# A change to a kernel

A Trainium2 kernel in raw Bass. Each change is traced through the code before it is run; then its result is given, and at the end why.

## The inputs

From the reference program:

~~~python
D_MODEL = 1024
BATCH = 1
SEQ = 512
DEPTH = 2
GRID_W = 64
CTX_LEN = 256
Q_BLOCK = 128
ROPE_BASE = 10000.0
LN_EPS = 1e-6
RMS_EPS = 1e-6
SUBLN_EPS = 1e-5
DA_HEADS = D_MODEL // 256
DA_DIM = 64
DA_VDIM = 2 * DA_DIM
MLA_HEADS = D_MODEL // 256
MLA_Q_RANK = D_MODEL // 4
MLA_KV_RANK = D_MODEL // 8
MLA_NOPE = 64
MLA_ROPE = 32
MLA_VDIM = 64
NA_HEADS = D_MODEL // 256
NA_DIM = 64
NA_KH = 8
NA_KW = 16
D_FF = 4 * D_MODEL
MIX_WIDTH = DA_HEADS * DA_VDIM + MLA_HEADS * MLA_VDIM + NA_HEADS * NA_DIM
IN_SIZES = (DA_HEADS * 2 * DA_DIM, DA_HEADS * 2 * DA_DIM, DA_HEADS * DA_VDIM,
            MLA_Q_RANK, MLA_KV_RANK, MLA_ROPE,
            NA_HEADS * NA_DIM, NA_HEADS * NA_DIM, NA_HEADS * NA_DIM)
IN_WIDTH = sum(IN_SIZES)
DN_ALPHA = (2.0 * DEPTH) ** 0.25
DN_BETA = (8.0 * DEPTH) ** -0.25
kernel_name = 'hybrid_parallel_head_dit_block'
_drawn_inputs = setup_inputs
def setup_inputs(seed: int = 0) -> dict:
    key = jax.random.key(seed)
    ks = jax.random.split(key, 24)
    def nrm(k, shape, s):
        return jax.random.normal(k, shape, jnp.float32) * s
    nl = DEPTH
    return {
        'x': nrm(ks[0], (BATCH, SEQ, D_MODEL), 1.0),
        'c': nrm(ks[1], (BATCH, D_MODEL), 1.0),
        'ctx': nrm(ks[2], (BATCH, CTX_LEN, D_MODEL), 1.0),
        'c_ctx': nrm(ks[3], (D_MODEL,), 1.0),
        'w_mod': nrm(ks[4], (nl, D_MODEL, 6 * D_MODEL), 0.5 * D_MODEL ** -0.5),
        'b_mod': nrm(ks[5], (nl, 6 * D_MODEL), 0.01),
        'w_in': nrm(ks[6], (nl, D_MODEL, IN_WIDTH), D_MODEL ** -0.5),
        'da_lam_q1': nrm(ks[7], (nl, DA_DIM), 0.1),
        'da_lam_k1': nrm(ks[8], (nl, DA_DIM), 0.1),
        'da_lam_q2': nrm(ks[9], (nl, DA_DIM), 0.1),
        'da_lam_k2': nrm(ks[10], (nl, DA_DIM), 0.1),
        'da_subln_g': 1.0 + nrm(ks[11], (nl, DA_VDIM), 0.01),
        'mla_q_norm_g': 1.0 + nrm(ks[12], (nl, MLA_Q_RANK), 0.01),
        'mla_w_uq': nrm(ks[13], (nl, MLA_Q_RANK, MLA_HEADS * (MLA_NOPE + MLA_ROPE)), MLA_Q_RANK ** -0.5),
        'mla_kv_norm_g': 1.0 + nrm(ks[14], (nl, MLA_KV_RANK), 0.01),
        'mla_w_ukv': nrm(ks[15], (nl, MLA_KV_RANK, MLA_HEADS * (MLA_NOPE + MLA_VDIM)), MLA_KV_RANK ** -0.5),
        'na_rpb': nrm(ks[16], (nl, NA_HEADS, 2 * NA_KH - 1, 2 * NA_KW - 1), 0.05),
        'w_out': nrm(ks[17], (nl, MIX_WIDTH, D_MODEL), DN_BETA * MIX_WIDTH ** -0.5),
        'ln1_g': 1.0 + nrm(ks[18], (nl, D_MODEL), 0.01),
        'ln1_b': nrm(ks[19], (nl, D_MODEL), 0.01),
        'w_ff1': nrm(ks[20], (nl, D_MODEL, D_FF), D_MODEL ** -0.5),
        'w_ff2': nrm(ks[21], (nl, D_FF, D_MODEL), DN_BETA * D_FF ** -0.5),
        'ln2_g': 1.0 + nrm(ks[22], (nl, D_MODEL), 0.01),
        'ln2_b': nrm(ks[23], (nl, D_MODEL), 0.01),
    }
def setup_inputs(seed=0):
    import zlib
    import numpy as np
    out = dict(_drawn_inputs(seed))
    spreads = {}
    factors = {'ctx': 3.088,
     'b_mod': 6.405,
     'da_lam_q1': 8.0,
     'da_lam_k1': 8.0,
     'da_lam_q2': 8.0,
     'da_lam_k2': 8.0,
     'da_subln_g': 8.0,
     'mla_q_norm_g': 8.0,
     'mla_w_uq': 7.913,
     'mla_kv_norm_g': 8.0,
     'mla_w_ukv': 3.166,
     'na_rpb': 64.0,
     'ln1_g': 4.079,
     'ln1_b': 4.091,
     'ln2_g': 3.907,
     'ln2_b': 4.03}
    for name, (base, spread) in spreads.items():
        noise = np.random.default_rng([zlib.crc32(name.encode()), seed]).standard_normal(out[name].shape)
        drawn = base * np.exp(spread * noise) if base else spread * noise
        out[name] = __import__('jax').numpy.asarray(drawn.astype(out[name].dtype))
    for name, factor in factors.items():
        out[name] = (out[name] * factor).astype(out[name].dtype)
    return out
~~~

## The kernel

This version passes the check below. Parts that the changes do not touch are left out, as marked.

~~~python
from contextlib import ExitStack
import numpy as np
import concourse.bass as bass
from concourse import mybir
P = 128
F32 = mybir.dt.float32
F32R = mybir.dt.float32r
ALU = mybir.AluOpType
ACT = mybir.ActivationFunctionType
AX = mybir.AxisListType
D = 1024
DEPTH = 2
GRID_W = 64
# ... lines 14 to 17 left out
LT = SEQ // P
NT = TOK // P
KT = D // P
HEADS = 4
HD = 64
DA_V = 2 * HD
ROPE = 32
MQ = HD + ROPE
Q_RANK, KV_RANK = D // 4, D // 8
# ... lines 27 to 32 left out
ALPHA = (2.0 * DEPTH) ** 0.25
# ... lines 34 to 38 left out
UW = 256
# ... lines 40 to 49 left out
WMOD_UNITS = 6 * D // UW
MR = 3
WM_FIRST = 2 * D // UW
V_BMOD, V_G1, V_B1, V_G2, V_B2, V_QN, V_KN, V_C, V_CC, V_ROWS = 0, 48, 56, 64, 72, 80, 82, 83, 91, 99
SHIFT1, SCALE1, GATE1, SHIFT2, SCALE2, GATE2 = (8 * i for i in range(6))
# ... lines 55 to 65 left out
        first = 0 if width == HD else HD
# ... lines 67 to 86 left out
def build(nc, A, out):
    ctx = ExitStack()
    with ctx:
        def sb(name, shape, dt=F32):
            return ctx.enter_context(nc.sbuf_tensor(name, shape, dt))
        def sem(name):
            return ctx.enter_context(nc.semaphore(name))
# ... lines 94 to 98 left out
        hid_hi = sb("hid_hi", [P, FG, TOK], F32R)
        hid_lo = sb("hid_lo", [P, FG, TOK], F32R)
# ... lines 101 to 107 stand in the diff
        mod_a = [[sb(f"mod_a{l}{w}", [P, KT, 2]) for w in range(2)] for l in range(DEPTH)]
        mod_b = [[sb(f"mod_b{l}{w}", [P, KT, 2]) for w in range(2)] for l in range(DEPTH)]
        silu = sb("silu", [P, 2, KT])
        silu_tmp = sb("silu_tmp", [P, 2, KT])
# ... lines 112 to 118 stand in the diff
        rms_inv = sb("rms_inv", [P, 2 * NT])
        neg_half = sb("neg_half", [P, 2 * NT])
        def ar(c, *dims, parts=P):
            n = int(np.prod(dims))
            v = arena[0:parts, c:c + n]
            if len(dims) == 2:
                v = v.rearrange("p (a b) -> p a b", b=dims[1])
            if len(dims) == 3:
                v = v.rearrange("p (a b c) -> p a b c", b=dims[1], c=dims[2])
            return v
# ... lines 129 to 134 stand in the diff
        da_p, da_pt, da_y = ar(9216, 2, 2, TOK), ar(12288, 2, TOK), ar(13824, 2, 512)
        da_o, da_junk = ar(14848, 2, 128), ar(15104, 128)
# ... lines 137 to 150 left out
        gate_row = ar(16384, 2, D)
        psum = ctx.enter_context(nc.psum_tensor("psum", [P, 8 * 512], F32))
        def bank(b, n=512, parts=P, at=0):
# ... lines 154 to 160 stand in the diff
        w_hi_ready, w_lo_ready = sem("w_hi_ready"), sem("w_lo_ready")
        const_landed, ident_landed, lamv_landed, pad_landed = (sem(n) for n in ("const_landed", "ident_landed", "lamv_landed", "pad_landed"))
# ... lines 163 to 171 stand in the diff
        pool_step = sem("pool_step")
# ... lines 173 to 176 left out
            def at(self, n):
                return self.sem, self.base + n
# ... lines 179 to 190 left out
        def ln_signals(l, w, turned):
# ... lines 192 to 194 left out
            return signals("ln", loaded=16 * T * (1 - w), gain_landed=64 if final else 32 if res else 0, res_gained=res, res_ready=res,
                           variance=T, rstd=T, stats=T, normed=T, turned=n, h_act=n, h_dve=n, hi=n, lo=n,
                           gate_landed=16 * (2 if T == NT else 1), stored=16 * T * w, out_gained=T * final, out_ready=T * final)
        X0 = signals("ln", turned=NT, h_act=NT, h_dve=NT, hi=NT, lo=NT)
        x_first_landed = sem("x_first_landed")
# ... lines 200 to 205 stand in the diff
        IN, ML, AT, YT, OP, LN, FF, BIAS = [], [], [], [], [], [], [], []
# ... lines 207 to 232 left out
        def in_unit(l, u):
            return l * N_UNITS + u
# ... lines 235 to 238 left out
        ITEMS = [[(qt, h) for qt in range(T_Q[l]) for h in range(HEADS)] for l in range(DEPTH)]
        block = ctx.enter_context(nc.Block())
        @block.sync
        def _(sp):
# ... lines 243 to 246 left out
            def projection(l, u):
                g = in_unit(l, u)
                if u < N_IN:
                    c, n = IN_UNITS[u]
                    src = A["w_in"][l, :, c:c + n]
                else:
# ... lines 253 to 270 stand in the diff
                wmod(n)
            for i in range(8):
                wmod(WM_FIRST + MR + i)
                if i % 2:
# ... lines 275 to 280 stand in the diff
                projection(l, N_IN)
# ... lines 282 to 289 stand in the diff
                with sp.Fori(0, GROUPS) as i:
# ... lines 291 to 300 left out
        def _(pool):
# ... lines 302 to 314 left out
            for l in range(DEPTH):
                for i, name in enumerate(("da_lam_q1", "da_lam_k1", "da_lam_q2", "da_lam_k2")):
                    pool.dma_start(lamv[:, 4 * l + i, :], A[name][l].partition_broadcast(P)).then_inc(lamv_landed, 16)
                pool.dma_start(subln[l][:, :], A["da_subln_g"][l].partition_broadcast(P)).then_inc(lamv_landed, 16)
                pool.dma_start(pad[0:HEADS * 15, l, 48:79], A["na_rpb"][l].rearrange("h y x -> (h y) x")).then_inc(pad_landed, 16)
            pool.wait_ge(pad_landed, 16 * DEPTH)
            for l in range(DEPTH):
                dst = skew_dram[l].rearrange("r (q x) -> r q x", x=129)[:, :, 0:P]
# ... lines 323 to 339 stand in the diff
                    pool.dma_start(y_dram[qt][:, off:off + width], y[:, qt % 2, :]).then_inc((s["y_stored0"], s["y_stored1"])[qt % 2].sem, 16)
                for i, q in enumerate((s["y_stored0"], s["y_stored1"])):
                    pool.wait_ge(*q.at(16 * len(range(i, T_Q[l], 2))))
            def gain_rows(s, l, w):
                pool.dma_start(gain_row[:, 0, :], A["ln1_g" if w == 0 else "ln2_g"][l].partition_broadcast(P)).then_inc(s["gain_landed"].sem, 16)
                pool.dma_start(gain_row[:, 1, :], A["ln1_b" if w == 0 else "ln2_b"][l].partition_broadcast(P)).then_inc(s["gain_landed"].sem, 16)
# ... lines 346 to 353 stand in the diff
                pool.tensor_tensor(x_res[:, t, :], x_res[:, t, :], gain_row[:, 1, :], ALU.add).then_inc(s["res_ready"].sem, 1)
            def spreads(s, l):
                for t in range(T_Q[l]):
                    st = ln_st[:, t, :]
# ... lines 358 to 361 left out
            for l in range(DEPTH):
                fence(pool, l, "inA")
                pool.dma_start(cos64, A["k_cos64"]).then_inc(IN[l][0]["tables"].sem, 16)
                pool.dma_start(sin64, A["k_sin64"]).then_inc(IN[l][0]["tables"].sem, 16)
                end()
                fence(pool, l, "atA")
# ... lines 368 to 381 stand in the diff
                    for h in range(HEADS):
                        r = h * 15 + 1 - rr
                        src = skew_dram[l, r:r + 14, 63:63 + GRID_W * P].rearrange("j (q k) -> q j k", k=P)[:, :, 0:GRID_W]
                        dst = na_bias[rr * GRID_W:(rr + 1) * GRID_W, h, :].rearrange("p (j k) -> p j k", k=GRID_W)
# ... lines 386 to 392 left out
                store_y(l, 2, 768, 256, na_y)
# ... lines 394 to 399 stand in the diff
# ... lines 400 to 403 left out
# ... lines 404 to 411 stand in the diff
# ... lines 412 to 441 left out
        def _(act):
            def end():
                act.drain().then_inc(act_phase, 1)
            def split(u):
                if isinstance(u, int) and u >= DEPTH * N_UNITS:
                    return
                split_at(u % 2, u // 2)
# ... lines 449 to 459 left out
                i.then_inc(s["h_act"].sem, 1)
                act.wait_ge(*s["h_act"].at(t + 1))
                act.wait_ge(*s["h_dve"].at(t + 1))
                act.activation(xt_hi[:, :, t * P:(t + 1) * P], h[:, t % 2, :].rearrange("p (k n) -> p k n", n=P), ACT.Copy).then_inc(s["hi"].sem, 1)
# ... lines 464 to 488 left out
            def beside(l, g, parts, n):
                s = IN[l][g] if parts else None
                for h in halves_beside(parts, len(ITEMS[l]), n):
# ... lines 492 to 499 left out
                    else:
                        w = IN_UNITS[u][1]
                        dst = ml_rows[:, i, 0:w] if u == 6 else ml_rows[:, i, Q_RANK:Q_RANK + w] if u == 7 else na_v[:, i, :]
                        act.activation(dst, bank(7, w), ACT.Copy).then_inc(s["part_copied"].sem, 1)
                    if h // 2 + 1 == len(parts) or parts[h // 2 + 1][1] != u:
                        split(in_unit(l, u + 2))
# ... lines 506 to 515 stand in the diff
                    for m in range(nmaps):
                        act.wait_ge(*s["negmax"].at(n * nmaps + m + 1))
                        b = 2 * m if nmaps == 2 else 2 * (n % 2)
                        if g == 2 and qt < LT:
                            act.activation(p[:, n % 2, 0, 0:SEQ], p[:, n % 2, 0, 0:SEQ], ACT.Exp, bias=st[:, 0:1], accum_out=st[:, 2:3])
                            act.activation(p[:, n % 2, 0, SEQ:TOK], bank(b + 1, CTX), ACT.Exp, bias=st[:, 0:1],
                                           accum_out=st[:, 3:4]).then_inc(s["probs"].sem, 1)
                        else:
                            act.activation(p[:, n % 2, m, 0:nk], bank(b, nk), ACT.Exp, bias=st[:, m:m + 1],
                                           accum_out=st[:, 2 + m:3 + m]).then_inc(s["probs"].sem, 1)
                def turned_copy(n):
                    nk = TOK if items[n][0] < LT else CTX
                    act.wait_ge(*s["turned"].at(n + 1))
# ... lines 529 to 547 stand in the diff
            for l in range(DEPTH):
# ... lines 549 to 552 left out
                for i in range(8):
                    dst = da_q[:, i, :] if i < HEADS else da_k[:, i - HEADS, :]
                    in_tile(s, i, 2 * (i % 2), P, da_raw, dst, HD ** -0.5 if i < HEADS else 1.0, i >= HEADS or q_ctx)
                    if i % 2:
                        split(in_unit(l, i // 2 + 2))
# ... lines 558 to 564 stand in the diff
                attention(l, 0, 2, da_p, da_pt, ML_PARTS[T])
# ... lines 566 to 573 stand in the diff
# ... lines 574 to 587 left out
                    act.activation(ml_v[:, t, :], bank(6 + t % 2, 256), ACT.Copy).then_inc(m["v_copied"].sem, 1)
# ... lines 589 to 597 left out
# ... lines 598 to 605 stand in the diff
# ... lines 606 to 659 left out
        def _(dve):
# ... lines 661 to 663 left out
            def link(ins):
                steps[0] += 1
                ins.then_inc(dve_step, 1)
                dve.wait_ge(dve_step, steps[0])
            def split(u):
                if isinstance(u, int) and u >= DEPTH * N_UNITS:
                    return
                split_at(u, u % 2)
# ... lines 672 to 680 stand in the diff
                link(dve.tensor_scalar(a[:, :, :], modv[l][:, sc:sc + KT, :], 1.0, None, ALU.add))
                if w == 0 and l == 0:
                    dve.tensor_copy(b[:, :, :], modv[l][:, sh:sh + KT, :]).then_inc(modv_ready, 1)
                    dve.wait_ge(modv_ready, 1)
                    return
                v, g0, b0 = (vec[l], V_G1, V_B1) if w == 1 else (vec[l - 1], V_G2, V_B2)
                link(dve.tensor_tensor(b[:, :, :], a[:, :, :], v[:, b0:b0 + KT].unsqueeze(2).broadcast_to([P, KT, 2]), ALU.mult))
                link(dve.tensor_tensor(b[:, :, :], b[:, :, :], modv[l][:, sh:sh + KT, :], ALU.add))
                link(dve.tensor_tensor(a[:, :, :], a[:, :, :], v[:, g0:g0 + KT].unsqueeze(2).broadcast_to([P, KT, 2]), ALU.mult))
# ... lines 690 to 697 left out
                i.then_inc(s["h_dve"].sem, 1)
# ... lines 699 to 702 left out
                                  xt_hi[:, :, tk].bitcast(F32), ALU.subtract).then_inc(s["lo"].sem, 1)
            dve.memset(rms_st[:, :], 1.0)
            dve.wait_ge(vec_turned, 1)
            dve.tensor_copy(vec[0][:, :], bank(4, V_ROWS)).then_inc(vec_ready, 1)
            dve.wait_ge(silu_exp, 1)
# ... lines 708 to 717 stand in the diff
# ... lines 718 to 741 left out
                dve.tensor_tensor(dst, tmp[r, 0, :], tmp[r, 1, :], ALU.add).then_inc(s["done"].sem, 1)
            def beside(l, parts, n):
                for h in halves_beside(parts, len(ITEMS[l]), n):
                    if h % 2 and (h // 2 + 1 == len(parts) or parts[h // 2 + 1][1] != parts[h // 2][1]):
                        split(in_unit(l, parts[h // 2][1] + 2))
            def attention(l, g, nmaps, p, y, dv, bias, parts):
                s = AT[l][g]
                items = ITEMS[l]
# ... lines 750 to 756 stand in the diff
                        if bias is not None and qt < LT:
                            if n >= 2:
                                dve.wait_ge(*s["turned"].at(n - 1))
                            j = (6 - 2 * qt) * GRID_W
                            dve.tensor_tensor_reduce(p[:, n % 2, 0, 0:SEQ], bank(b, SEQ), bias[:, h, j:j + SEQ], 1.0, 3.0 * MASKED,
                                                     ALU.add, ALU.max, st[:, 8:9])
                            link(dve.tensor_reduce(st[:, 9:10], bank(b + 1, CTX), AX.X, ALU.max))
                            dve.tensor_scalar(st[:, 0:1], st[:, 8:9], st[:, 9:10], -1.0, ALU.max, ALU.mult).then_inc(s["negmax"].sem, 1)
                        else:
                            dve.tensor_reduce(st[:, m:m + 1], bank(b, nk), AX.X, ALU.max, negate=True).then_inc(s["negmax"].sem, 1)
# ... lines 767 to 773 stand in the diff
                    dve.scalar_tensor_tensor(out=p[:, n % 2, 0, 0:nk], in0=p[:, n % 2, 1, 0:nk], scalar=st[:, 5:6],
# ... lines 775 to 781 stand in the diff
                    if bias is not None and qt < LT:
                        link(dve.tensor_tensor(st[:, 2:3], st[:, 2:3], st[:, 3:4], ALU.add))
# ... lines 784 to 795 left out
                    dve.tensor_scalar(st[:, 8:9], st[:, 7:8], SUBLN_EPS, None, ALU.add).then_inc(s["mean_square"].sem, 1)
                def sub_norm(n):
                    qt, h = items[n]
# ... lines 799 to 825 stand in the diff
# ... lines 826 to 828 left out
                dve.tensor_scalar(rms_eps[:, :], rms_st[:, :], RMS_EPS, None, ALU.add).then_inc(m["mean_squares"].sem, 1)
# ... lines 830 to 842 left out
            for l in range(DEPTH):
# ... lines 844 to 847 left out
# ... lines 848 to 861 stand in the diff
                end()
# ... lines 863 to 868 stand in the diff
                dve.wait_ge(*s["rot"].at(HEADS + 1))
                dve.wait_ge(*s["done"].at(HEADS))
# ... lines 871 to 873 left out
                dve.tensor_tensor(ml_t[r, 0, :], ml_t[r, 0, :], ml_t[r, 1, :], ALU.add).then_inc(s["done"].sem, 1)
# ... lines 875 to 878 left out
# ... lines 879 to 889 stand in the diff
                    dve.wait_ge(*YT[l]["hi"].at(t + 1))
# ... lines 891 to 896 stand in the diff
                dve.wait_ge(*s["gate_landed"].at(16 * (2 if T == NT else 1)))
# ... lines 898 to 1003 left out
        def _(pe):
            def end():
                pe.drain().then_inc(pe_phase, 1)
            def products(outs, lhs, rhs, start=True, stop=True):
                ks = lhs[0]
                for i, k in enumerate(ks):
                    l_hi, l_lo = lhs[1](k)
                    for n, (a, half) in enumerate(((l_hi, 0), (l_hi, 1), (l_lo, 0))):
                        for c, o in enumerate(outs):
                            ins = pe.matmul(o, a, rhs(k, c)[half], start=start and i == 0 and n == 0,
                                            stop=stop and i == len(ks) - 1 and n == 2)
# ... lines 1015 to 1032 stand in the diff
            pe.wait_ge(silu_ready, 1)
            for n in range(WM_FIRST):
                wmod_unit(n)
# ... lines 1036 to 1041 stand in the diff
            end()
# ... lines 1043 to 1052 left out
            def row_tile(slot, t, width, o):
                wh, wl = w_view(w_hi, slot, width), w_view(w_lo, slot, width)
                return products([o], (range(KT), lambda k: xt(k, t * P, P)), lambda k, c: (wh[:, k, :], wl[:, k, :]))
# ... lines 1056 to 1076 left out
            def attention(l, g, nmaps, q, k, v, p, pt, dv, parts):
# ... lines 1078 to 1081 left out
                def scores(n):
                    qt, h = items[n]
                    k0, nk = keys(qt)
                    for m in range(nmaps):
                        if nmaps == 2:
                            b = 2 * m
                            if n >= 1:
                                pe.wait_ge(*s["probs"].at(2 * (n - 1) + m + 1))
                        else:
                            b = 2 * (n % 2)
                            if n >= 2:
                                pe.wait_ge(*s["probs"].at(n - 1))
                        for c in range(0, nk, 512):
                            w = min(512, nk - c)
                            ins = pe.matmul(bank(b, w, at=c), q(h, m)[:, qt * P:(qt + 1) * P], k(h, m)[:, k0 + c:k0 + c + w], start=True, stop=True)
                        ins.then_inc(s["scores"].sem, 1)
# ... lines 1098 to 1105 left out
                def values(n):
                    qt, h = items[n]
                    k0, nk = keys(qt)
                    pe.wait_ge(*s["turned_copied"].at(n + 1))
                    if n >= 1:
                        pe.wait_ge(*s["mean_square" if nmaps == 2 else "y"].at(n))
                    for c in range(nk // P):
                        ins = pe.matmul(bank(6, dv), pt[:, n % 2, c * P:(c + 1) * P], v[:, k0 // P + c, h * dv:(h + 1) * dv],
                                        start=c == 0, stop=c == nk // P - 1)
                    ins.then_inc(s["mixed_values"].sem, 1)
                scores(0)
# ... lines 1117 to 1122 stand in the diff
                            scores(n + 1)
                        turn_probs(n)
# ... lines 1125 to 1138 stand in the diff
                s = IN[l][0]
# ... lines 1140 to 1156 left out
                for n in range(2 * NT):
# ... lines 1158 to 1168 stand in the diff
                fence(pe, l, "atA")
                attention(l, 0, 2, lambda h, m: da_q[m * HD:(m + 1) * HD, h, :], lambda h, m: da_k[m * HD:(m + 1) * HD, h, :],
                          da_v, da_p, da_pt, DA_V, ML_PARTS[T])
                end()
# ... lines 1173 to 1179 stand in the diff
                        pe.wait_ge(*m["evacuated"].at(t - 1))
# ... lines 1181 to 1203 left out
                for h in range(HEADS):
# ... lines 1205 to 1208 left out
                    for c, (c0, w) in enumerate(chunks(l, True)):
                        ins = pe.matmul(bank(2 * (h % 2) + c, w, HD), ml_wkv[:, h * P:h * P + HD], ml_ckv[:, c0:c0 + w], start=True, stop=True)
                    ins.then_inc(s["tile"].sem, 1)
# ... lines 1212 to 1219 stand in the diff
                    pe.matmul(bank(6 + t % 2, 256), ml_ckv[:, t * P:(t + 1) * P], wv, start=True, stop=True).then_inc(m["v_ready"].sem, 1)
# ... lines 1221 to 1225 left out
                attention(l, 2, 1, lambda h, m: na_q[(h % 2) * HD:(h % 2 + 1) * HD, h // 2, :],
# ... lines 1227 to 1237 stand in the diff
                for u in range(N_OUT):
# ... lines 1239 to 1302 left out
~~~

## The check

Each version is built for the chip and then run in the instruction-level simulator with its race detector on. The run must end, and the outputs must be finite and agree with the reference within bounds. A version can fail by a data race, a semaphore race, a deadlock, NaN or inf, wrong values, a read of memory that it has not written, or a refusal by the build. The simulator fills memory that was never written with NaN and refuses most reads of bytes that still belong to an earlier tile.

## Change 1, to the kernel above

~~~diff
--- before.py
+++ after.py
@@ -101,7 +101,7 @@
         arena = sb("arena", [P, 20480])
         rot64, rot32 = sb("rot64", [P, P]), sb("rot32", [MQ, MQ])
         ident = sb("ident", [P, P])
-        gate_t = sb("gate_t", [96, P])
+        mod_rows = sb("mod_rows", [96, P])
         mask = sb("mask", [P, GRID_W])
         vec = [sb(f"vec{l}", [P, V_ROWS]) for l in range(DEPTH)]
         modv = [sb(f"modv{l}", [P, 48, 2]) for l in range(DEPTH)]
@@ -112,7 +112,7 @@
         neg_lam = [sb(f"neg_lam{l}", [P, 1]) for l in range(DEPTH)]
         lam_tmp = sb("lam_tmp", [P, 4])
         subln = [sb(f"subln{l}", [P, DA_V]) for l in range(DEPTH)]
-        att_st = sb("att_st", [P, 4, 12])
+        att_st = sb("att_st", [P, 6, 12])
         ln_st = sb("ln_st", [P, NT, 17])
         rms_st = sb("rms_st", [P, 2 * NT])
         rms_eps = sb("rms_eps", [P, 2 * NT])
@@ -129,6 +129,7 @@
         x_first, h32_first = ar(0, NT, D), ar(10240, 2, D)
         vrow, lamv, pad, lam_junk = ar(6144, DEPTH, P), ar(6400, 4 * DEPTH, HD), ar(6912, DEPTH, P), ar(7168, HD)
         wm_rings = [ar(12288, MR, KT, UW), ar(3584, MR, KT, UW)]
+        mod_row = [[ar(c, D, parts=2) for c in cs] for cs in ((18432, 19456), (9728, 19456))]
         da_q, da_k, da_v = ar(0, HEADS, TOK), ar(3072, HEADS, TOK), ar(6144, NT, HEADS * DA_V)
         da_raw, da_t = ar(9216, 2, SEQ), ar(10240, 2, SEQ)
         cos64, sin64 = ar(11264, SEQ), ar(11776, SEQ)
@@ -154,7 +155,7 @@
             return psum[0:parts, b * 512 + at:b * 512 + at + n]
         y_dram = nc.dram_tensor("y_scratch", [NT, P, D], F32).ap()
         x_dram = nc.dram_tensor("x_scratch", [NT, P, D], F32).ap()
-        gate_dram = nc.dram_tensor("gate_scratch", [DEPTH, 48, 2, P], F32).ap()
+        mod_dram = nc.dram_tensor("mod_scratch", [DEPTH, 2, 6 * D], F32).ap()
         skew_dram = nc.dram_tensor("skew_scratch", [DEPTH, HEADS * 15, SKEW], F32).ap()
         pe_phase, act_phase, dve_phase, pool_phase = (sem(n) for n in ("pe_phase", "act_phase", "dve_phase", "pool_phase"))
         raw_landed = [sem("raw_landed0"), sem("raw_landed1")]
@@ -163,9 +164,10 @@
         vrow_landed = [sem("vrow_landed0"), sem("vrow_landed1")]
         wm_landed = [sem(f"wm_landed{i}") for i in range(MR)]
         wm_used = sem("wm_used")
-        pad_zeroed, skew_written, gate_written = sem("pad_zeroed"), sem("skew_written"), sem("gate_written")
+        pad_zeroed, skew_written = sem("pad_zeroed"), sem("skew_written")
+        b_landed, row_added, mod_stored = [sem("b_landed0"), sem("b_landed1")], sem("row_added"), sem("mod_stored")
         vec_turned, silu_exp, silu_ready, vec_ready = sem("vec_turned"), sem("silu_exp"), sem("silu_ready"), sem("vec_ready")
-        modv_ready, gate_turned, gate_copied = sem("modv_ready"), sem("gate_turned"), sem("gate_copied")
+        modv_ready, mod_rows_landed, mod_turned = sem("modv_ready"), sem("mod_rows_landed"), sem("mod_turned")
         lam_dot, lam_exp = sem("lam_dot"), sem("lam_exp")
         dve_step = sem("dve_step")
         act_step = sem("act_step")
@@ -200,6 +202,10 @@
         ML_PARTS = {T: [("rows", 6, t) for t in range(T)] + [("rows", 7, t) for t in range(NT)] for T in set(T_Q)}
         NA_PARTS = {T: [("features", u, i, c, n) for u in (8, 9) for i in range(2) for c, n in ((0, SEQ), (SEQ, CTX))
                         if u == 9 or c == 0 or T == NT] + [("rows", 10, t) for t in range(NT)] for T in set(T_Q)}
+        VU = D // UW
+        def wmod_bank(n):
+            return 7 if n >= WMOD_UNITS else 6 + n % 2
+        MOD_COLUMNS = [(0, 0, 16), (0, 16, 48), (1, 0, 48)]
         def halves_beside(parts, items, n):
             h = 2 * len(parts)
             return range(n * h // items, (n + 1) * h // items)
@@ -253,18 +259,36 @@
                     c, n = (u - N_IN) * UW, UW
                     src = A["w_out"][l, :, c:c + n]
                 load(g, w_view(w_raw, g, n), src.rearrange("(k p) n -> p k n", p=P)).then_inc(raw_landed[g % 2], 16)
+            def b_row(v):
+                l, m = v // 6, v % 6
+                if v >= 2:
+                    sp.wait_ge(mod_stored, 16 * (v - 1))
+                sp.dma_start(mod_row[l][v % 2], A["b_mod"][l, m * D:(m + 1) * D].partition_broadcast(2)).then_inc(b_landed[v % 2], 16)
+            def store_row(v):
+                l, m = v // 6, v % 6
+                sp.wait_ge(row_added, VU * (v + 1))
+                if v:
+                    sp.wait_ge(mod_stored, 16 * v)
+                sp.dma_start(mod_dram[l][:, m * D:(m + 1) * D], mod_row[l][v % 2]).then_inc(mod_stored, 16)
             def wmod(n):
                 l, m = n // WMOD_UNITS, n % WMOD_UNITS
+                if n % VU == 0 and m >= 2 * VU:
+                    b_row(n // VU)
+                if n % VU == VU - 1 and m >= 2 * VU - 1 and n != WM_FIRST + VU - 1:
+                    store_row(n // VU - 1)
                 if n >= MR:
                     sp.wait_ge(wm_used, n - MR + 1)
                 sp.dma_start(wm_rings[l][:, n % MR, :, :], A["w_mod"][l, :, m * UW:(m + 1) * UW].rearrange("(k p) n -> p k n", p=P))\
                     .then_inc(wm_landed[n % MR], 16)
+            b_row(0)
+            b_row(1)
             for n in range(MR):
                 wmod(n)
             projection(0, 0)
             projection(0, 1)
             for n in range(MR, WM_FIRST):
                 wmod(n)
+            store_row(1)
             projection(0, 2)
             projection(0, 3)
             for n in range(WM_FIRST, WM_FIRST + MR):
@@ -275,6 +299,7 @@
                     projection(0, 4 + i // 2)
             for i in range(WM_FIRST + MR + 8, WMOD_UNITS):
                 wmod(i)
+            store_row(5)
             for l in range(DEPTH):
                 for u in range(8 if l == 0 else 0, N_IN):
                     projection(l, u)
@@ -282,8 +307,11 @@
                 projection(l, N_IN + 1)
                 if l == 0:
                     fence(sp, 0, "atC")
+                    b_row(6)
+                    b_row(7)
                     for n in range(WMOD_UNITS, 2 * WMOD_UNITS):
                         wmod(n)
+                    store_row(11)
                 for u in range(N_IN + 2, N_IN + N_OUT):
                     projection(l, u)
                 u0 = in_unit(l, N_IN + N_OUT)
@@ -323,17 +351,20 @@
                 src = pad[0:HEADS * 15, l, :].unsqueeze(1).broadcast_to([HEADS * 15, GRID_W, P])
                 pool.dma_start(dst, src).then_inc(skew_written, 16)
             pool.wait_ge(skew_written, 16 * DEPTH)
+            def load_mod_rows(i):
+                l, first, last = MOD_COLUMNS[i]
+                pool.wait_ge(mod_stored, 16 * (6 * l + last // KT))
+                for strm in range(2):
+                    pool.dma_start(mod_rows[strm * (last - first):(strm + 1) * (last - first), :],
+                                   mod_dram[l, strm, first * P:last * P].rearrange("(n p) -> n p", p=P)).then_inc(mod_rows_landed, 16)
+            load_mod_rows(0)
             end()
-            def store_gates(l):
-                pool.wait_ge(gate_copied, l + 1)
-                pool.dma_start(gate_dram[l].rearrange("n s p -> (n s) p"), gate_t[:, :]).then_inc(gate_written, 16)
-                pool.wait_ge(gate_written, 16 * (l + 1))
             def store_y(l, g, off, width, y):
                 s = AT[l][g]
                 for qt in range(T_Q[l]):
                     if g == 0:
                         for n in range(HEADS * qt, HEADS * (qt + 1)):
-                            st = att_st[:, n % 4, :]
+                            st = att_st[:, n % 6, :]
                             pool.wait_ge(*s["mean_square"].at(n + 1))
                             pool.tensor_tensor(st[:, 9:10], st[:, 8:9], neg_half[:, 0:1], ALU.pow).then_inc(s["rms"].sem, 1)
                     pool.wait_ge(*s["y"].at(HEADS * (qt + 1)))
@@ -346,8 +377,8 @@
             def gate_rows(s, l, w):
                 gate = GATE1 if w == 0 else GATE2
                 for strm in range(2 if T_Q[l] == NT else 1):
-                    pool.dma_start(gate_row[:, strm, :].rearrange("p (k n) -> p k n", n=P),
-                                   gate_dram[l, gate:gate + KT, strm, :].partition_broadcast(P)).then_inc(s["gate_landed"].sem, 16)
+                    pool.dma_start(gate_row[:, strm, :],
+                                   mod_dram[l, strm, gate * P:gate * P + D].partition_broadcast(P)).then_inc(s["gate_landed"].sem, 16)
             def residual(s, t, src):
                 pool.tensor_tensor(x_res[:, t, :], src[:, t, :], gain_row[:, 0, :], ALU.mult).then_inc(s["res_gained"].sem, 1)
                 pool.wait_ge(*s["res_gained"].at(t + 1))
@@ -368,14 +399,14 @@
                 store_y(l, 0, 0, 512, da_y)
                 end()
                 fence(pool, l, "inB")
+                if l == 0:
+                    load_mod_rows(1)
                 pool.dma_start(ml_wq[:, :, :], A["mla_w_uq"][l].rearrange("(k p) n -> p k n", p=P)).then_inc(ML[l]["weights"].sem, 16)
                 pool.dma_start(ml_wkv[:, :], A["mla_w_ukv"][l]).then_inc(ML[l]["weights"].sem, 16)
                 pool.dma_start(cos32, A["k_cos32"]).then_inc(IN[l][1]["tables"].sem, 16)
                 pool.dma_start(sin32, A["k_sin32"]).then_inc(IN[l][1]["tables"].sem, 16)
                 pool.wait_ge(*ML[l]["mean_squares"].at(1))
                 pool.tensor_tensor(rms_inv[:, :], rms_eps[:, :], neg_half[:, :], ALU.pow).then_inc(ML[l]["rms"].sem, 1)
-                if l == 0:
-                    store_gates(0)
                 end()
                 fence(pool, l, "atB")
                 for rr in range(2):
@@ -394,6 +425,8 @@
                 end()
                 fence(pool, l, "yT")
                 s = LN[l][0]
+                if l == 0:
+                    load_mod_rows(2)
                 for t in range(T_Q[l]):
                     if t >= 2:
                         pool.wait_ge(*YT[l]["turned"].at(t - 1))
@@ -404,8 +437,6 @@
                 for t in range(T_Q[l]):
                     src = x_dram[t] if l else A["x"][0, t * P:(t + 1) * P, :] if t < LT else A["ctx"][0, (t - LT) * P:(t - LT + 1) * P, :]
                     pool.dma_start(x_res[:, t, :], src).then_inc(s["loaded"].sem, 16)
-                if l == 0:
-                    store_gates(1)
                 end()
                 fence(pool, l, "out")
                 if l:
@@ -506,10 +537,9 @@
             def attention(l, g, nmaps, p, pt, parts):
                 s = AT[l][g]
                 items = ITEMS[l]
-                lead = 1 if nmaps == 2 else 2
                 def exps(n):
                     qt, h = items[n]
-                    st = att_st[:, n % 4, :]
+                    st = att_st[:, n % 6, :]
                     nk = TOK if qt < LT else CTX
                     if n >= 2:
                         act.wait_ge(*s["turned"].at(n - 1))
@@ -529,19 +559,17 @@
                     if n >= 2:
                         act.wait_ge(*s["mixed_values"].at(n - 1))
                     act.activation(pt[:, n % 2, 0:nk], bank(4, nk), ACT.Copy).then_inc(s["turned_copied"].sem, 1)
+                lead = 1 if nmaps == 2 else 2
                 for n in range(lead):
                     exps(n)
                 if lead == 2:
                     turned_copy(0)
                 for n in range(len(items)):
+                    if n + lead < len(items):
+                        exps(n + lead)
                     if n + lead - 1 < len(items):
                         turned_copy(n + lead - 1)
-                    if n + lead < len(items):
-                        exps(n + lead)
                     beside(l, g + 1, parts, n)
-            def gate_copy(l):
-                act.wait_ge(gate_turned, l + 1)
-                act.activation(gate_t[:, :], bank(7, P, 96), ACT.Copy).then_inc(gate_copied, 1)
             def norm(s, t):
                 act.wait_ge(*s["stats"].at(t + 1))
                 act.activation(acc[:, t, :], acc[:, t, :], ACT.Identity, bias=ln_st[:, t, 16:17], scale=ln_st[:, t, 15:16]).then_inc(s["normed"].sem, 1)
@@ -558,7 +586,7 @@
                 for u in range(2):
                     for t in range(NT):
                         act.wait_ge(*s["v"].at(u * NT + t + 1))
-                        act.activation(da_v[:, t, u * UW:(u + 1) * UW], bank(6 - 2 * (t % 2), UW), ACT.Copy).then_inc(s["v_copied"].sem, 1)
+                        act.activation(da_v[:, t, u * UW:(u + 1) * UW], bank(4 + t % 2, UW), ACT.Copy).then_inc(s["v_copied"].sem, 1)
                     split(in_unit(l, 4 + u + 2))
                 end()
                 fence(act, l, "atA")
@@ -566,8 +594,6 @@
                 end()
                 fence(act, l, "inB")
                 s, m = IN[l][1], ML[l]
-                if l == 0:
-                    gate_copy(0)
                 for t in range(NT):
                     act.wait_ge(*m["turned"].at(t + 1))
                     b = 4 + t % 2
@@ -598,8 +624,6 @@
                 attention(l, 2, 1, na_p, na_pt, [])
                 end()
                 fence(act, l, "yT")
-                if l == 0:
-                    gate_copy(1)
                 for t in range(T):
                     act.wait_ge(*YT[l]["turned"].at(t + 1))
                     act.activation(xt_hi[:, :, t * P:(t + 1) * P], bank(2 * (t % 2), D).rearrange("p (k n) -> p k n", n=P), ACT.Copy).then_inc(YT[l]["hi"].sem, 1)
@@ -672,9 +696,17 @@
             def split_at(u, slot):
                 dve.wait_ge(w_hi_ready, u + 1)
                 dve.tensor_tensor(w_lo[:, slot, :], w_raw[:, slot, :], w_hi[:, slot, :].bitcast(F32), ALU.subtract).then_inc(w_lo_ready, 1)
-            def modulation(l, first, last):
-                link(dve.tensor_tensor(modv[l][:, first:last, :], bank(7, 2 * (last - first), at=2 * first).rearrange("p (n s) -> p n s", s=2),
-                                       vec[l][:, V_BMOD + first:V_BMOD + last].unsqueeze(2).broadcast_to([P, last - first, 2]), ALU.add))
+            def add_row(n):
+                l, v = n // WMOD_UNITS, n // VU
+                dve.wait_ge(wm_used, n + 1)
+                if n % VU == 0:
+                    dve.wait_ge(b_landed[v % 2], 16 * (v // 2 + 1))
+                dst = mod_row[l][v % 2][:, n % VU * UW:(n % VU + 1) * UW]
+                dve.tensor_tensor(dst, bank(wmod_bank(n), UW, 2), dst, ALU.add).then_inc(row_added, 1)
+            def modulation(i, b):
+                l, first, last = MOD_COLUMNS[i]
+                dve.wait_ge(mod_turned, i + 1)
+                link(dve.tensor_copy(modv[l][:, first:last, :], bank(b, 2 * (last - first)).rearrange("p (s n) -> p n s", s=2)))
             def factors(l, w):
                 sh, sc = (SHIFT1, SCALE1) if w == 0 else (SHIFT2, SCALE2)
                 a, b = mod_a[l][w], mod_b[l][w]
@@ -708,10 +740,11 @@
             link(dve.tensor_scalar(silu_tmp[:, :, :], silu_tmp[:, :, :], 1.0, None, ALU.add))
             link(dve.reciprocal(silu_tmp[:, :, :], silu_tmp[:, :, :]))
             dve.tensor_tensor(silu[:, :, :], vec[0][:, V_C:V_ROWS].rearrange("p (s k) -> p s k", k=KT), silu_tmp[:, :, :], ALU.mult).then_inc(silu_ready, 1)
-            split(0)
-            split(1)
-            dve.wait_ge(wm_used, WM_FIRST)
-            modulation(0, 0, SCALE1 + KT)
+            for n in range(WM_FIRST):
+                add_row(n)
+                if n in (3, 5):
+                    split(n // 2 - 1)
+            modulation(0, 6)
             factors(0, 0)
             for t in range(NT):
                 modulated(X0, t, 0, 0, h32_first)
@@ -750,7 +783,7 @@
                 def maxima(n):
                     qt, h = items[n]
                     nk = TOK if qt < LT else CTX
-                    st = att_st[:, n % 4, :]
+                    st = att_st[:, n % 6, :]
                     for m in range(nmaps):
                         dve.wait_ge(*s["scores"].at(n * nmaps + m + 1))
                         b = 2 * m if nmaps == 2 else 2 * (n % 2)
@@ -767,7 +800,7 @@
                 def mix(n):
                     qt, h = items[n]
                     nk = TOK if qt < LT else CTX
-                    st = att_st[:, n % 4, :]
+                    st = att_st[:, n % 6, :]
                     dve.wait_ge(*s["probs"].at(2 * n + 2))
                     link(dve.reciprocal(st[:, 4:5], st[:, 3:4]))
                     link(dve.tensor_scalar(st[:, 5:6], st[:, 2:3], st[:, 4:5], neg_lam[l][:, 0:1], ALU.mult, ALU.mult))
@@ -775,7 +808,7 @@
                                              in1=p[:, n % 2, 0, 0:nk], op0=ALU.mult, op1=ALU.add).then_inc(s["mixed"].sem, 1)
                 def finish(n):
                     qt, h = items[n]
-                    st = att_st[:, n % 4, :]
+                    st = att_st[:, n % 6, :]
                     o = bank(6, dv)
                     dst = y[:, qt % 2, h * dv:(h + 1) * dv]
                     dve.wait_ge(*s["probs"].at((n + 1) * nmaps))
@@ -799,27 +832,32 @@
                     dve.wait_ge(*s["rms"].at(n + 1))
                     if h == 0 and qt >= 2:
                         dve.wait_ge(*(s["y_stored0"], s["y_stored1"])[qt % 2].at(16 * (qt // 2)))
-                    dve.scalar_tensor_tensor(out=y[:, qt % 2, h * dv:(h + 1) * dv], in0=da_o[:, n % 2, :], scalar=att_st[:, n % 4, 9:10],
+                    dve.scalar_tensor_tensor(out=y[:, qt % 2, h * dv:(h + 1) * dv], in0=da_o[:, n % 2, :], scalar=att_st[:, n % 6, 9:10],
                                              in1=subln[l][:, :], op0=ALU.mult, op1=ALU.mult).then_inc(s["y"].sem, 1)
                 if nmaps == 2:
                     maxima(0)
-                    for n in range(len(items)):
-                        mix(n)
+                    for n in range(len(items) + 1):
+                        if n < len(items):
+                            mix(n)
                         if n + 1 < len(items):
                             maxima(n + 1)
+                        if n >= 2:
+                            sub_norm(n - 2)
                         if n >= 1:
-                            sub_norm(n - 1)
+                            finish(n - 1)
+                        if n < len(items):
+                            beside(l, parts, n)
+                    sub_norm(len(items) - 1)
+                else:
+                    for n in range(3):
+                        maxima(n)
+                    for n in range(len(items)):
+                        if n + 3 < len(items):
+                            maxima(n + 3)
                         finish(n)
                         beside(l, parts, n)
-                    sub_norm(len(items) - 1)
-                else:
-                    maxima(0)
-                    maxima(1)
-                    for n in range(len(items)):
-                        if n + 2 < len(items):
-                            maxima(n + 2)
-                        finish(n)
-                        beside(l, parts, n)
+                        if g == 2 and l == 0:
+                            add_row(WMOD_UNITS + n)
             def norm_rows(l, n_q):
                 m = ML[l]
                 parts = [(k, c, w, t) for t in range(NT) for k, c, w in ((0, 0, Q_RANK), (1, Q_RANK, KV_RANK)) if k or t < n_q]
@@ -848,14 +886,15 @@
                 for i in range(8):
                     dst = da_q[:, i, 0:SEQ] if i < HEADS else da_k[:, i - HEADS, 0:SEQ]
                     rotate(s, i, 4 + i % 2, P, 0, da_raw, da_t, dst, cos64, sin64)
+                    if l == 0:
+                        add_row(WM_FIRST + i)
                     if i % 2:
                         split(in_unit(l, i // 2 + 2))
-                for u in range(2):
-                    split(in_unit(l, 4 + u + 2))
-                if l == 0:
-                    dve.wait_ge(wm_used, WMOD_UNITS)
-                    modulation(0, SCALE1 + KT, 48)
-                    factors(0, 1)
+                for n in range(2 * NT):
+                    if l == 0 and WM_FIRST + 8 + n < WMOD_UNITS:
+                        add_row(WM_FIRST + 8 + n)
+                    if n % NT == NT - 1:
+                        split(in_unit(l, 4 + n // NT + 2))
                 end()
                 fence(dve, l, "atA")
                 attention(l, 0, 2, da_p, da_y, DA_V, None, ML_PARTS[T])
@@ -863,6 +902,9 @@
                 fence(dve, l, "inB")
                 s, m = IN[l][1], ML[l]
                 norm_rows(l, T)
+                if l == 0:
+                    modulation(1, 7)
+                    factors(0, 1)
                 dve.wait_ge(*s["tables"].at(32))
                 for h in range(HEADS):
                     rotate(s, h, 4 + h % 2, MQ, 0, ml_raw, ml_t, ml_q[:, h, 0:SEQ], cos32, sin32)
@@ -879,11 +921,6 @@
                 fence(dve, l, "atC")
                 dve.wait_ge(*BIAS[l]["ready"].at(1))
                 attention(l, 2, 1, na_p, na_y, HD, na_bias, [])
-                if l == 0:
-                    dve.wait_ge(wm_used, 2 * WMOD_UNITS)
-                    modulation(1, 0, 48)
-                    factors(1, 0)
-                    factors(1, 1)
                 end()
                 fence(dve, l, "yT")
                 for t in range(T):
@@ -891,6 +928,10 @@
                     tk = slice(t * P, (t + 1) * P)
                     dve.tensor_tensor(xt_lo[:, :, tk], bank(2 * (t % 2), D).rearrange("p (k n) -> p k n", n=P),
                                       xt_hi[:, :, tk].bitcast(F32), ALU.subtract).then_inc(YT[l]["lo"].sem, 1)
+                if l == 0:
+                    modulation(2, 7)
+                    factors(1, 0)
+                    factors(1, 1)
                 end()
                 fence(dve, l, "out")
                 s = LN[l][0]
@@ -1015,18 +1056,23 @@
                 return ins
             def turn(s, t, rows):
                 if t >= 2:
-                    pe.wait_ge(*s["lo"].at(t - 1))
+                    for name in ("h_act", "h_dve") if "h_act" in s else ("hi", "lo"):
+                        pe.wait_ge(*s[name].at(t - 1))
                 for k in range(KT):
                     ins = pe.transpose(bank(2 * (t % 2), P, at=k * P), rows[:, k * P:(k + 1) * P], ident[:, :])
                 ins.then_inc(s["turned"].sem, 1)
             def wmod_unit(n):
-                l, m, k = n // WMOD_UNITS, n % WMOD_UNITS, n % MR
+                l, k = n // WMOD_UNITS, n % MR
                 pe.wait_ge(wm_landed[k], 16 * (n // MR + 1))
-                for half in range(2):
-                    for kt in range(KT):
-                        ins = pe.matmul(bank(7, 2, at=4 * m + 2 * half), wm_rings[l][:, k, kt, half * P:(half + 1) * P],
-                                        silu[:, :, kt], start=kt == 0, stop=kt == KT - 1)
+                if n >= 2:
+                    pe.wait_ge(row_added, n if n >= WMOD_UNITS else n - 1)
+                for kt in range(KT):
+                    ins = pe.matmul(bank(wmod_bank(n), UW, 2), silu[:, :, kt], wm_rings[l][:, k, kt, :], start=kt == 0, stop=kt == KT - 1)
                 ins.then_inc(wm_used, 1)
+            def turn_mod_rows(i, b):
+                n = 2 * (MOD_COLUMNS[i][2] - MOD_COLUMNS[i][1])
+                pe.wait_ge(mod_rows_landed, 32 * (i + 1))
+                pe.transpose(bank(b, n), mod_rows[0:n, :], ident[0:n, 0:n]).then_inc(mod_turned, 1)
             pe.wait_ge(ident_landed, 16)
             pe.wait_ge(vrow_landed[0], 16 * 9)
             pe.transpose(bank(4, V_ROWS), vrow[0:V_ROWS, 0, :], ident[0:V_ROWS, 0:V_ROWS]).then_inc(vec_turned, 1)
@@ -1036,6 +1082,8 @@
             pe.wait_ge(x_first_landed, 16 * NT)
             for t in range(NT):
                 turn(X0, t, x_first[:, t, :])
+                if t == 1:
+                    turn_mod_rows(0, 6)
             pe.wait_ge(vrow_landed[1], 16 * 9)
             pe.transpose(bank(5, V_ROWS), vrow[0:V_ROWS, 1, :], ident[0:V_ROWS, 0:V_ROWS]).then_inc(vec_turned, 1)
             pe.wait_ge(const_landed, 16 * 3)
@@ -1117,6 +1165,7 @@
                 if nmaps == 1:
                     scores(1)
                     turn_probs(0)
+                    scores(2)
                 for n in range(len(items)):
                     if nmaps == 2:
                         if n + 1 < len(items):
@@ -1125,14 +1174,17 @@
                     else:
                         if n + 1 < len(items):
                             turn_probs(n + 1)
-                        if n + 2 < len(items):
-                            scores(n + 2)
+                        if n + 3 < len(items):
+                            scores(n + 3)
                     beside(l, g + 1, parts, n)
                     if g == 2 and l == 0:
                         wmod_unit(WMOD_UNITS + n)
-                    values(n)
-            def turn_gates(l):
-                pe.transpose(bank(7, P, 96), modv[l][:, :, :].rearrange("p n s -> p (n s)"), ident[:, :]).then_inc(gate_turned, 1)
+                    if nmaps == 1:
+                        values(n)
+                    elif n >= 1:
+                        values(n - 1)
+                if nmaps == 2:
+                    values(len(items) - 1)
             for l in range(DEPTH):
                 T = T_Q[l]
                 fence(pe, l, "inA")
@@ -1158,11 +1210,11 @@
                     u, t = n // NT, n % NT
                     if t == 0:
                         weights_ready(in_unit(l, 4 + u))
-                    if n == 1:
-                        pe.wait_ge(*s["done"].at(7))
+                    if n < 2:
+                        pe.wait_ge(*s["done"].at(7 + n))
                     if n >= 2:
                         pe.wait_ge(*s["v_copied"].at(n - 1))
-                    row_tile(in_unit(l, 4 + u), t, UW, bank(6 - 2 * (t % 2), UW)).then_inc(s["v"].sem, 1)
+                    row_tile(in_unit(l, 4 + u), t, UW, bank(4 + t % 2, UW)).then_inc(s["v"].sem, 1)
                     if l == 0 and WM_FIRST + 8 + n < WMOD_UNITS:
                         wmod_unit(WM_FIRST + 8 + n)
                 end()
@@ -1173,7 +1225,7 @@
                 fence(pe, l, "inB")
                 s, m = IN[l][1], ML[l]
                 if l == 0:
-                    turn_gates(0)
+                    turn_mod_rows(1, 7)
                 for t in range(NT):
                     pe.wait_ge(*m["normed"].at(t + 1))
                     if t >= 2:
@@ -1212,8 +1264,6 @@
                 pe.wait_ge(*s["done"].at(HEADS))
                 pe.matmul(psum[HD:MQ, 4 * 512:5 * 512], rot32[HD:MQ, HD:MQ], ml_kr[HD:MQ, 0:SEQ], start=True, stop=True).then_inc(s["rot"].sem, 1)
                 wv = ml_wkv[:, :].rearrange("p (h n) -> p h n", n=P)[:, :, HD:P]
-                if l == 0:
-                    pe.wait_ge(gate_copied, 1)
                 for t in range(NT):
                     if t >= 2:
                         pe.wait_ge(*m["v_copied"].at(t - 1))
@@ -1227,11 +1277,11 @@
                           lambda h, m: na_k[(h % 2) * HD:(h % 2 + 1) * HD, h // 2, :], na_v, na_p, na_pt, HD, [])
                 end()
                 fence(pe, l, "yT")
-                if l == 0:
-                    turn_gates(1)
                 for t in range(T):
                     pe.wait_ge(*(YT[l]["loaded0"], YT[l]["loaded1"])[t % 2].at(16 * (t // 2 + 1)))
                     turn(YT[l], t, y_in[:, t % 2, :])
+                if l == 0:
+                    turn_mod_rows(2, 7)
                 end()
                 fence(pe, l, "out")
                 s = LN[l][0]
~~~

### Trace

1. Diff, in order.
 - `gate_t` is renamed `mod_rows` [96,P]. `att_st` grows from 4 to 6 slots (+96 bytes per partition). `mod_row` is two [2,1024] views per layer: words 18432 and 19456 for layer 0, 9728 and 19456 for layer 1.
 - `gate_dram` becomes `mod_dram` [2,2,6144]. Three gate semaphores go; `b_landed` x2, `row_added`, `mod_stored`, `mod_rows_landed`, `mod_turned` come.
 - Sync: `b_row`, `store_row`, calls inside `wmod`. Pool: `load_mod_rows` three times; `gate_rows` reads `mod_dram`.
 - ACT: `exps` before `turned_copy`; V copies from banks 4/5; gate copies removed.
 - DVE: `add_row`, new `modulation`, moved `factors`, deeper attention pipelines.
 - PE: swapped `wmod_unit` operands on banks 6/7, `turn_mod_rows`, new waits in `turn`, V tiles on banks 4/5, `values` one item later, `gate_copied` wait removed.

2. Operands. `pe.matmul(bank(wmod_bank(n), UW, 2), silu[:, :, kt], wm_rings[l][:, k, kt, :]...)`: lhsT [128,2], rhs [128,256], out [2,256], 1 KiB in one bank. Row s is stream s. `add_row` has one PSUM input and one SBUF input, both at partition 0, so it meets the Trainium skill's PSUM page, which allows VectorE one PSUM tensor. Transposes take 32, 64 and 96 rows with an identity of that size, and `mod_rows` has 96.

3. Index meaning. `load_mod_rows(0)` puts stream s, chunk n at row s*16+n; the transpose puts it at column s*16+n; `"p (s n) -> p n s"` returns `modv[:, n, s]`. Cases 1 (32 per stream) and 2 (48) work alike. `gate * P` is 2048 for GATE1, the third vector of 1024. b_mod is added once, in `add_row`; the new `modulation` only copies.

4. Row ring. VU=4. `b_row(v)` waits `mod_stored` 16*(v-1), so store v-2 has freed the slot. Calls: 0 and 1, then n=8,12,16,20 give 2..5; 6 and 7, then n=32,36,40,44 give 8..11. Stores: n=7 gives 0; then explicit 1; n=11 is skipped; 15,19,23 give 2,3,4; explicit 5; n=31..47 give 6..10; explicit 11. Each store first waits `16 * v`, so `mod_stored` never has two DMAs in flight. `b_landed[v % 2]` is awaited at 16*(v//2+1): v=6 needs 64, after v=0,2,4,6. v=7 reuses word 19456 after v=5: `b_row(7)` waits 96. Closed.

5. Does sync hang? At n=7 it needs `row_added` 4 and has loaded units 0..6. PE unit 3 needs `row_added` 2. DVE `split(0)` after unit 3 needs projection 0, already issued; earlier the same splits ran before `modulation`, so ACT's part does not await `modv_ready`. At n=15 `store_row(2)` needs 12: `add_row(11)`, unit 11 loaded at i=0, and `split(2)`, `split(3)` loaded before. At n=19 it needs 16, given by `add_row(15)` after `rotate` 7. At n=23 it needs 20, units up to 22 loaded. `split(6)` in DVE trip n=5 needs projection 6, issued at i=5. PE unit 8+i needs `add_row(6+i)`, after rotate i-2; the PE loop that issues those rotations is left out.

6. Banks 6/7. PE unit n<24 waits `row_added` n-1, so unit n-2 has left its bank; units from 24 all use bank 7 and wait n. `turn_mod_rows(0, 6)` waits for landed rows, which follow both stores and so `row_added` 8. V tiles: rotate 6 used bank 4 and rotate 7 bank 5; `if n < 2: pe.wait_ge(*s["done"].at(7 + n))` covers both. For n>=2, `v_copied` n-1 frees the tile of n-2, same parity as NT=6. ACT reads the same `4 + t % 2`.

7. First modulation. Pool waits 32, loads; PE turns after t=1, and turns 0 and 1 await nothing of DVE; DVE waits `mod_turned` 1. Turn t=2 follows `h_act` 1. No cycle.

8. `turn` no longer waits `lo`: can h slot t%2 be overwritten while lo(t-2) reads it? Bank: `h_act` and `h_dve` at t-1 are its two readers. ACT write at t: before it ACT's `modulated` itself waits `lo` at t-1 (in left-out lines), so lo(t-2) has ended. DVE write at t: before it DVE's `modulated` too waits `lo` at t-1, so lo(t-2) has ended; and lo(t-2) consumed `xt_hi`, so hi(t-2) had ended (both waits are in left-out lines). It closes. YT has hi and lo as bank readers and waits for both.

9. Removed `gate_copied` before the ML V loop, whose t=1 writes bank 7. DVE reads bank 7 in `modulation(1, 7)`, before the rotations; PE has `pe.wait_ge(*s["done"].at(HEADS))` before that loop. Ordered. `mod_rows` loads 1 and 2 follow fences after the transposes 0 and 1.

10. Differential attention, 24 items. PE trip n: scores(n+1) after exps(n); turn_probs(n) after mix(n); values(n-1) after turned_copy(n-1) and finish(n-2). DVE trip n: mix(n), maxima(n+1), sub_norm(n-2), finish(n-1). ACT trip n: exps(n+1), turned_copy(n) needing values(n-2). Trip 0: exps(1) needs maxima(1), which needs scores(1), which needs exps(0): fine. Trip 10: finish(9) needs values(9), issued in PE trip 10 after turn_probs(10), needing mix(10), earlier on DVE. Trip 24 runs sub_norm(22) and finish(23); PE's trailing values(23) serves it; sub_norm(23) follows. `da_o[n % 2]` is rewritten by finish(n) in trip n+1, after sub_norm(n-2) in trip n. Pool's y wait of 4 for qt=0 needs sub_norm(3) in trip 5, needing rms 4, already given.

11. One-map attention. PE: scores 0, 1, turn 0, scores 2. maxima(2) waits `turned` 1, issued before scores(2). Trip n: maxima(n+3) waits turned n+2, from turn_probs(n+1), which precedes scores(n+3) on PE. ACT trip 1: exps(3) needs turned 2 from PE trip 0; turned_copy(2) needs values(0). PE trip 1 turn_probs(2) needs probs 3 and copy 1, both in ACT trip 0. Score banks: scores(n) awaits exps(n-2), after its maxima. `att_st` slot n+3 was last used by n-3, finished.

12. atC units: wmod_unit(24+n) waits `row_added` 24+n, given by DVE trip n-1, whose finish(n-1) needs values(n-1), earlier on PE. add_row(32) waits 80 on `b_landed[0]`, from b_row(8) after store 6, needing only units to 28. Good.

13. Arena. Layer 0 rings end at 18432; layer 1 rings end at 9728; gate_row ends at 18432. Shown attention buffers end at 15232. The NA and ML addresses are in left-out lines and nothing rests on them. Pool waits 96 in inB and 192 at the start of yT before its next loads, so the last stores finish before those arena writes.

14. `gate_rows` reads layer 0 after Pool waited 96, layer 1 after 192. `factors(0,1)` in inB and `factors(1,*)` in yT precede the "out" fence and LN, their consumer.

15. Nothing found fails. The riskiest new access is the h slot reuse after `turn` dropped `lo`, closed by the `lo` waits in `modulated`; next is bank 7, closed by `done` at HEADS. Residual doubt is in unprinted addresses and PE's projection loop. A pass is forecast.

Verdict before the run: it passes the check (chance of passing: 86 in 100).

### Result

The version passed the check.

## Why change 1 passed

A near version failed with a data race:

~~~text
PsumBankConflict: PSUM bank conflict (core 0): DVE READ(psum) and the earlier PE WRITE(psum) both use PSUM bank 7, partitions 0-31, and nothing orders them: the earlier instruction is PE instruction #17 and engine DVE is only synchronized with PE instructions through #9.
Prior Instruction I-5950 :  PE Matmult out=[dt.float32@psum_set+3840:[[4096, 2], [1, 256]]] in=[dt.float32@arena_set+16128:[[20480, 128], [1, 256]], dt.float32@silu_set+7:[[16, 128], [8, 2]]] start_tensor_calc=False stop_tensor_calc=True tile_size=(128, 32) tile_position=(0, 0)  update:S[wm_used]++1
[cut]
~~~

From that version to this one (the hunks that bear on the fault; one other is left out):

~~~diff
--- before.py
+++ after.py
@@ -204,4 +204,6 @@
                         if u == 9 or c == 0 or T == NT] + [("rows", 10, t) for t in range(NT)] for T in set(T_Q)}
         VU = D // UW
+        def wmod_bank(n):
+            return 7 if n >= WMOD_UNITS else 6 + n % 2
         MOD_COLUMNS = [(0, 0, 16), (0, 16, 48), (1, 0, 48)]
         def halves_beside(parts, items, n):
@@ -585,5 +587,5 @@
                     for t in range(NT):
                         act.wait_ge(*s["v"].at(u * NT + t + 1))
-                        act.activation(da_v[:, t, u * UW:(u + 1) * UW], bank(6 - 2 * (t % 2), UW), ACT.Copy).then_inc(s["v_copied"].sem, 1)
+                        act.activation(da_v[:, t, u * UW:(u + 1) * UW], bank(4 + t % 2, UW), ACT.Copy).then_inc(s["v_copied"].sem, 1)
                     split(in_unit(l, 4 + u + 2))
                 end()
@@ -701,5 +703,5 @@
                     dve.wait_ge(b_landed[v % 2], 16 * (v // 2 + 1))
                 dst = mod_row[l][v % 2][:, n % VU * UW:(n % VU + 1) * UW]
-                dve.tensor_tensor(dst, bank(7, UW, 2, at=n % 2 * UW), dst, ALU.add).then_inc(row_added, 1)
+                dve.tensor_tensor(dst, bank(wmod_bank(n), UW, 2), dst, ALU.add).then_inc(row_added, 1)
             def modulation(i, b):
                 l, first, last = MOD_COLUMNS[i]
@@ -1064,7 +1066,7 @@
                 pe.wait_ge(wm_landed[k], 16 * (n // MR + 1))
                 if n >= 2:
-                    pe.wait_ge(row_added, n - 1)
+                    pe.wait_ge(row_added, n if n >= WMOD_UNITS else n - 1)
                 for kt in range(KT):
-                    ins = pe.matmul(bank(7, UW, 2, at=n % 2 * UW), silu[:, :, kt], wm_rings[l][:, k, kt, :], start=kt == 0, stop=kt == KT - 1)
+                    ins = pe.matmul(bank(wmod_bank(n), UW, 2), silu[:, :, kt], wm_rings[l][:, k, kt, :], start=kt == 0, stop=kt == KT - 1)
                 ins.then_inc(wm_used, 1)
             def turn_mod_rows(i, b):
@@ -1209,9 +1211,9 @@
                     if t == 0:
                         weights_ready(in_unit(l, 4 + u))
-                    if n == 1:
-                        pe.wait_ge(*s["done"].at(7))
+                    if n < 2:
+                        pe.wait_ge(*s["done"].at(7 + n))
                     if n >= 2:
                         pe.wait_ge(*s["v_copied"].at(n - 1))
-                    row_tile(in_unit(l, 4 + u), t, UW, bank(6 - 2 * (t % 2), UW)).then_inc(s["v"].sem, 1)
+                    row_tile(in_unit(l, 4 + u), t, UW, bank(4 + t % 2, UW)).then_inc(s["v"].sem, 1)
                     if l == 0 and WM_FIRST + 8 + n < WMOD_UNITS:
                         wmod_unit(WM_FIRST + 8 + n)
~~~

The risky place is the PSUM bank that the modulation units share. PE writes one [2,256] row per unit while DVE's `add_row` reads the row before it. The PSUM page of the Trainium skill says two engines may not touch one bank × quadrant at once, even at disjoint columns.

The near version put every unit in bank 7, at `at=n % 2 * UW`, and let unit n start after `row_added` n-1, that is, once unit n-2 had been read. Unit n could then write one half of bank 7 while DVE read unit n-1 from the other half. The message shows this kind of pair: a DVE read and a PE write of 256 columns by 2 partitions in bank 7, which nothing orders. The write's offset 3840 is bank 7 plus 256, the odd half.

The passing version keeps the distance of two but alternates banks for layer 0, `return 7 if n >= WMOD_UNITS else 6 + n % 2`; for layer 1, all in bank 7, it waits `n if n >= WMOD_UNITS else n - 1`, so unit n-1 has been read. Bank 6 had held even-parity V tiles, so these move to `bank(4 + t % 2, UW)`, with `done` 7 and 8 awaited first.

On a chip. No chip run of this version is shown, and a pass in the simulator leaves that open.

The trace in hindsight. The forecast was right. Step 6 decided it: banks 6 and 7 alternate, layer 1 waits n, and the V tiles leave bank 6. Step 12 recounts the layer 1 wait correctly.

Step 9 holds on the printed lines: it orders the bank 7 read of `modulation(1, 7)` through `done` at HEADS. Step 8's conclusion rests partly on the left-out wait for `hi`. Step 5 rests on the left-out PE rotation loop, and step 13 on unprinted NA and ML addresses; the run settles these for the simulator only. Step 13's words that nothing rests on those addresses are wrong: after the "atC" fence `b_row(6)` fills the layer 1 row at word 9728 while the NA attention runs, so the NA buffers must lie elsewhere. No false number was found in the steps: stores, `b_landed` 64 and `mod_stored` 96 and 192 recount the same.

To carry over. When a producer runs one unit ahead of its PSUM reader, check that the two units lie in different banks, or at least different quadrants, not merely different columns, and that whatever else used the newly taken bank has moved or is waited for.
